# A change to a kernel

A Trainium2 kernel in raw Bass. Each change is traced through the code before it is run; then its result is given, and at the end why.

## The inputs

From the reference program:

~~~python
D_MODEL = 1024
BATCH = 1
SEQ = 256
DEPTH = 1
GRID_W = 64
MEM_LEN = 256
HG_HEADS = 8
HG_DIM = 128
HG_WIDTH = HG_HEADS * HG_DIM
HG_CHUNK = 64
NA_HEADS = 8
NA_DIM = 64
NA_WIDTH = NA_HEADS * NA_DIM
NA_KH = 8
NA_KW = 16
CA_HEADS = 4
CA_DIM = 128
CA_WIDTH = CA_HEADS * CA_DIM
N_BRANCH = 3
D_FF = 2816
CONV_W = 3
EPS = 1e-6
F_FLOOR = 1e-12
MASK_NEG = -1e30
IN_SIZES = (HG_WIDTH,) * 5 + (NA_WIDTH,) * 3 + (CA_WIDTH,) + (D_MODEL,) * N_BRANCH
IN_COLS = sum(IN_SIZES)
DEPTH_2 = 2
N_MIXERS = 2
N_RWKV_LAYERS = (DEPTH_2 + 1) // 2
N_GMLP_LAYERS = DEPTH_2 // 2
N_MEM = 256
RWKV_HEAD = 64
RWKV_HEADS = D_MODEL // RWKV_HEAD
LORA_DECAY = 64
LORA_AAA = 64
LORA_GATE = 160
GN_EPS = 64e-5
GMLP_CHUNK = 128
GMLP_WIDTH = 2 * D_MODEL
GMLP_GROUP_DIM = 128
GMLP_GROUPS = GMLP_WIDTH // GMLP_GROUP_DIM
XATTN_HEADS = 4
XATTN_HEAD_DIM = D_MODEL // XATTN_HEADS
RMS_EPS = 1e-6
_drawn_inputs = setup_inputs
def setup_inputs(seed=0):
    out = dict(first_inputs(seed))
    for name, value in second_inputs(seed + 1).items():
        if name != "x":
            out[name + "_2"] = value
    return out
def setup_inputs(seed=0):
    import zlib
    import numpy as np
    out = dict(_drawn_inputs(seed))
    spreads = {}
    factors = {'norm_mix': 3.487,
     'hg_gnorm': 4.847,
     'na_rpb': 3.557,
     'mem_norm': 8.0,
     'conv_b': 5.129,
     'mem_norm_2': 6.436,
     'xattn_norm_2': 8.0,
     'rwkv_w1_2': 4.467,
     'rwkv_w2_2': 4.595,
     'rwkv_k_k_2': 3.447,
     'rwkv_ln_b_2': 8.0,
     'gmlp_v_norm_2': 6.969,
     'ffn2_norm_2': 3.661,
     'gmlp_b_s_2': 2.883}
    for name, (base, spread) in spreads.items():
        noise = np.random.default_rng([zlib.crc32(name.encode()), seed]).standard_normal(out[name].shape)
        drawn = base * np.exp(spread * noise) if base else spread * noise
        out[name] = __import__('jax').numpy.asarray(drawn.astype(out[name].dtype))
    for name, factor in factors.items():
        out[name] = (out[name] * factor).astype(out[name].dtype)
    return out
~~~

## The kernel

This version passes the check below. Parts that the changes do not touch are left out, as marked.

~~~python
from contextlib import ExitStack
import numpy as np
import concourse.bass as bass
from concourse import mybir
F32 = mybir.dt.float32
F32R = mybir.dt.float32r
I32 = mybir.dt.int32
ALU = mybir.AluOpType
ACT = mybir.ActivationFunctionType
AX = mybir.AxisListType.X
P = 128
D = 1024
KT = D // P
T = 256
# ... lines 15 to 17 left out
FP = KT * T
HG_H, HG_D = 8, 128
NA_H, NA_D, NA_COLS, NA_WIN = 8, 64, 64, 16
CA_H, CA_D = 4, 128
XA_H, XA_D = 4, 256
RW_H, RW_D, CH = 16, 64, 64
NCH = T // CH
GM_W, GM_G = 2048, 16
# ... lines 26 to 36 left out
PARAMS = [
# ... lines 38 to 49 left out
CONSTS = ["ident", "flip", "ones", "head_ones"] + [f"pair{m}" for m in LEVELS] + [f"upper{m}" for m in LEVELS] + [
    "lower1", "strict", "incl", "causal"]
CCOL = {name: 128 * i for i, name in enumerate(CONSTS)}
C_RESET = 128 * len(CONSTS)
C_WINDOW = C_RESET + T
N_CONST = C_WINDOW + NA_COLS
SEGMENTS = [
    ("mem_k", 2, 2), ("mem_v", 2, 2), ("w_in", 40, 40), ("na_o", 4, 2), ("ca_o", 4, 2), ("hg_o", 4, 4),
# ... lines 58 to 62 left out
SEG, BLK = {}, {}
_seg = _blk = 0
for _name, _banks, _blocks in SEGMENTS:
    SEG[_name], BLK[_name] = _seg, _blk
# ... lines 67 to 69 left out
OPERAND = {n: i for i, n in enumerate(
    ["mem", "mix0", "hg", "merged", "ffn0", "ffn1", "rw0", "rw1", "rw2", "rw3", "rw4", "rw5", "lora", "rw_o", "mem2",
     "x0", "ffn2", "ffn3", "mix2", "gm0", "gm1", "x1", "ffn4"])}
RW_ORDER = [0, 1, "b0", "b1", 2, "b2", "b3", 3, "b4", "b5", 4, "b6", "b7", 5, "b8", "b9", "b10", "b11"]
NORM = {n: i for i, n in enumerate(
    ["mem", "mix0", "ffn0", "fin0", "ffn1", "mix1", "mem2", "x0", "ffn2", "ffn3", "mix2", "x1", "ffn4", "fin2"])}
LATE = ("ffn0", "ffn1", "x0", "ffn2", "ffn3", "x1", "ffn4")
PLAIN = {n: i for i, n in enumerate(n for n in NORM if n not in LATE)}
XUP = {n: i for i, n in enumerate(
# ... lines 79 to 88 stand in the diff
""".split()
class Bag:
    pass
class Link:
    def __init__(self, eng, sem):
# ... lines 94 to 103 left out
def build(nc, a):
    ctx = ExitStack()
    with ctx:
# ... lines 107 to 109 left out
        def both(name, pages=1):
            at = -(-nc.sbuf_base // 32) * 32
            plain = sb(name, [P, pages * FP])
            split = [nc.alloc_sbuf_tensor_at(f"{name}_r{i}", [P, FP], F32R, offset=at + 4 * FP * i)[:, :]
                     for i in range(pages)]
            return plain, split
        t.x = sb("x", [P, FP])
        t.h, (t.h_r,) = both("h")
        t.sq, (t.sq_r,) = both("sq")
        t.work, (t.work_r,) = both("work")
# ... lines 120 to 122 left out
        t.pages, t.page_r = both("pages", N_PAGES)
        t.page = [t.pages[:, i * FP:(i + 1) * FP] for i in range(N_PAGES)]
        t.const = sb("const", [P, N_CONST])
# ... lines 126 to 157 left out
def load_program(sp, a, t, s):
    def load(n, slot, first=False):
# ... lines 160 to 163 left out
    sp.dma_start(t.const[:], a.consts).then_inc(s["consts_in"], 16)
# ... lines 165 to 167 left out
        load(n, n, first=True)
    sp.dma_start(t.x[:], a.x_t).then_inc(s["x_in"], 16)
    for row in range(T // NA_COLS):
        part = slice(NA_COLS * (1 - row % 2), NA_COLS * (2 - row % 2))
        dst = t.page[14 + row // 2][part, :].rearrange("p (h r c) -> p h r c", h=NA_H, r=4)
        for h in range(NA_H):
            sp.dma_start(dst[:, h], a.bias_window(h, row)).then_inc(s["bias_in"], 16)
# ... lines 175 to 180 left out
def tensor_program(pe, t, s):
# ... lines 182 to 191 left out
    def bank_free(n):
        if not isinstance(n, int) or n >= BANKS:
            pe.wait_ge(s["u_evac"], n - (BANKS - 1))
    def up_block(n, bank, b, act, name=None):
        bank_free(n)
        for hf in range(2):
            w = piece(b, hf)
            for kk in range(4):
                k = 4 * hf + kk
                operand_part(name, k)
                for j in range(2):
                    cols = slice(kk * 256 + j * P, kk * 256 + (j + 1) * P)
                    mm = split_mm(ps[:, bank, j * T:(j + 1) * T], [x[:, cols] for x in w],
# ... lines 205 to 207 left out
    def token_block(n, bank, b, act, name=None):
        bank_free(n)
        for hf in range(2):
            w = piece(b, hf)
            for kk in range(4):
                k = 4 * hf + kk
                operand_part(name, k)
                for tb in range(TB):
                    mm = split_mm(ps[:, bank, tb * 256:(tb + 1) * 256], [x[:, kk * 256:(kk + 1) * 256] for x in w],
# ... lines 217 to 224 stand in the diff
                for k in range(4):
                    mm = split_mm(ps[:, (SEG[seg] + n) % BANKS, j * T:(j + 1) * T],
                                  [x[:, k * 256 + j * P:k * 256 + (j + 1) * P] for x in w],
                                  [x[:, k * T:(k + 1) * T] for x in act], start=j == 0 and k == 0, stop=k == 3)
            mm.then_inc(s["piece_done"], 1)
    def project(seg, act, first=0, n=4, groups=1, token=False, name=None):
        n0, b0 = SEG[seg] + first, BLK[seg] + first
        body = token_block if token else up_block
        if groups > 1:
            with pe.Fori(0, groups) as i:
                for k in range(n):
                    body(i * n + (n0 + k), (n0 + k) % BANKS, At(i * n + (b0 + k), b0 + k), act)
            return
        for k in range(n):
            body(n0 + k, (n0 + k) % BANKS, b0 + k, act, None if k else name)
# ... lines 240 to 244 left out
    def norm_sum(name):
        for hf in range(2):
            pe.wait_ge(s["norm_part"], 2 * NORM[name] + hf + 1)
            mm = pe.matmul(ps[:, 4, 0:T], cst(t, "ones"), t.work[:, hf * T:(hf + 1) * T], start=hf == 0, stop=hf == 1)
        mm.then_inc(s["norm_sum"], 1)
    norm_parts = (t.sq_r, t.h_r)
    def ffn(f, seg, name):
        n, b = SEG[seg], BLK[seg]
# ... lines 253 to 264 left out
        pe.wait_ge(s["norm_var"], NORM[name] + 1)
        if f == 0:
            pe.wait_ge(s["zero_row"], 1)
# ... lines 268 to 280 left out
        for j in range(KT):
# ... lines 282 to 284 left out
            if j % 2:
                mm.then_inc(s["acc_done"], 1)
        pe.wait_ge(s["acc_done"], 4 * (f + 1))
        pe.sem_inc(s["piece_done"], 2)
    def attention(g0, heads, q, k, v, kcs, dcs, dst_rows, bias=None):
        def scores(g):
            h = g - g0
            if g >= 2:
                pe.wait_ge(s["att_exp"], g - 1)
            for qb in range(TB):
                if bias:
                    pe.matmul(ps[:, 4 + g % 2, qb * 256:(qb + 1) * 256], cst(t, "flip"), bias(h, qb),
                              start=True, stop=False, skip_group_check=True)
                for c in range(kcs):
                    mm = pe.matmul(ps[:, 4 + g % 2, qb * 256:(qb + 1) * 256], q(h, c)[:, qb * P:(qb + 1) * P],
                                   k(h, c), start=c == 0 and not bias, stop=c == kcs - 1, skip_group_check=bool(bias))
            mm.then_inc(s["att_scores"], 1)
        def turn(g):
            pe.wait_ge(s["att_prob"], g + 1)
            if g >= 1:
                pe.wait_ge(s["att_turned_sb"], g)
            for qb in range(TB):
                for mb in range(TB):
                    mm = pe.transpose(ps[:, 6, mb * 256 + qb * P:mb * 256 + (qb + 1) * P],
                                      att_buf(t, g)[:, qb * 256 + mb * P:qb * 256 + (mb + 1) * P], cst(t, "ident"))
            mm.then_inc(s["att_turned"], 1)
        def mix(g):
            h = g - g0
            pe.wait_ge(s["att_turned_sb"], g + 1)
            if g >= 1:
                pe.wait_ge(s["att_low"], g)
            for c in range(dcs):
                for mb in range(TB):
                    mm = pe.matmul(ps[dst_rows(h), 7, c * T:(c + 1) * T], v(h, c, mb),
                                   att_turned(t, g)[:, mb * T:(mb + 1) * T], start=mb == 0, stop=mb == TB - 1)
            mm.then_inc(s["att_out"], 1)
        scores(g0)
        for g in range(g0, g0 + heads):
            if g + 1 < g0 + heads:
                scores(g + 1)
            turn(g)
            mix(g)
    pe.wait_ge(s["consts_in"], 32)
    norm_sum("mem")
    mem_parts = (t.page_r[2], t.page_r[1])
    project("mem_k", mem_parts, n=2, name="mem")
    norm_sum("mix0")
    project("mem_v", mem_parts, n=2, token=True)
    project("w_in", norm_parts, name="mix0")
    project("w_in", norm_parts, first=4, token=True)
# ... lines 335 to 341 stand in the diff
    pr = lambda h: slice(NA_D * (h % 2), NA_D * (h % 2 + 1))
    attention(0, NA_H,
              lambda h, c: t.page[5][pr(h), h // 2 * T:(h // 2 + 1) * T],
              lambda h, c: t.page[5][pr(h), half + h // 2 * T:half + (h // 2 + 1) * T],
              lambda h, c, mb: t.page[6][:, mb * 512 + h * NA_D:mb * 512 + (h + 1) * NA_D],
              1, 1, pr, lambda h, qb: t.page[14 + qb][:, h * 256:(h + 1) * 256])
    whole = lambda h: slice(0, P)
    attention(NA_H, CA_H,
              lambda h, c: t.page[6][:, half + h * T:half + (h + 1) * T],
# ... lines 351 to 361 stand in the diff
        if level == "same":
            queries = t.page[0][:, hh * 1024:(hh + 1) * 1024]
        for j in range(8):
            h, b = j // 2, j % 2
            qb = 1 - b if level == 128 else b
            mm = pe.matmul(ps[:, 4 + 2 * (i % 2) + j // 4, (j % 4) * P:(j % 4 + 1) * P],
                           keys[:, h * T + b * P:h * T + (b + 1) * P], queries[:, h * T + qb * P:h * T + (qb + 1) * P],
                           start=True, stop=True)
        mm.then_inc(s["hg_sc"], 1)
    pe.wait_ge(s["hg_kept"], len(HG_STEPS))
    for h in range(HG_H):
# ... lines 373 to 377 left out
        if h % 2:
            mm.then_inc(s["hg_av"], 1)
    for q in range(4):
        pe.wait_ge(s["hg_sq"], q + 1)
        pe.matmul(ps[:, q, :], cst(t, "ones"), t.page[6][:, q * 512:(q + 1) * 512],
                  start=True, stop=True).then_inc(s["hg_var"], 1)
    project("hg_o", (t.page_r[6], t.page_r[5]), name="hg")
    project("w_out", (t.page_r[11], t.page_r[10]), name="merged")
    ffn(0, "ffn0", "ffn0")
    norm_sum("fin0")
    ffn(1, "ffn1", "ffn1")
    norm_sum("mix1")
    for i, seg in enumerate(("rw_r", "rw_k", "rw_v")):
        project(seg, mix_parts(t, i), name=f"rw{i}")
# ... lines 392 to 395 left out
    first = [[x[k // 4][:, (k % 4) * 256:(k % 4) * 256 + 256] for k in range(KT)] for x in (wh, wl)]
# ... lines 397 to 408 left out
    for which in range(3):
# ... lines 410 to 412 left out
        for j in range(KT):
            out = ps[:, 4 + j // 2, (j % 2) * T:(j % 2 + 1) * T]
            cols = slice(j * P, (j + 1) * P)
# ... lines 416 to 422 left out
        if which == 0:
            mm.then_inc(s["lora_mm"], 1)
        else:
            mm.then_inc(s["piece_done"], which)
    for q in range(4):
        pe.wait_ge(s["rw_kk2"], q + 1)
        if q == 0:
            pe.wait_ge(s["u_evac"], SEG["rw_o"])
# ... lines 431 to 465 left out
    def invert_y(c, lv):
        q, buf = inv_at(c, lv), inv_buf(t, c)
# ... lines 468 to 478 left out
    def invert_z(c, lv):
        q, buf, xt = inv_at(c, lv), inv_buf(t, c), inv_xt(t, c)
# ... lines 481 to 500 left out
        page = base[c // 4]
# ... lines 502 to 505 left out
    pe.wait_ge(s["rw_zero"], 1)
    for n_ in range(NCH):
# ... lines 508 to 524 left out
        for c in range(KT):
            for e in range(2):
                cols = slice(c * P + e * RW_D, c * P + (e + 1) * RW_D)
# ... lines 528 to 532 left out
        if n_ < NCH - 1:
            for c in range(KT):
                out = ps[:, c // 4, (c % 4) * P:(c % 4 + 1) * P]
                cols = slice(c * P, (c + 1) * P)
# ... lines 537 to 540 left out
        if n_ % 2:
            for c in range(KT):
                for e in range(2):
                    out = ps[e * RW_D:(e + 1) * RW_D, 4 + c // 2, (c % 2) * T + b * P:(c % 2) * T + (b + 1) * P]
                    cols = slice(c * P + e * RW_D, c * P + (e + 1) * RW_D)
# ... lines 546 to 564 left out
    def memory_attention(i, name):
# ... lines 566 to 568 left out
        pe.wait_ge(s["u_evac"], SEG[f"xq{i}"] + 4)
# ... lines 570 to 574 left out
        for k in range(4):
            n = SEG[f"xo{i}"] + k
            bank_free(n)
            for hf in range(2):
                w = piece(BLK[f"xo{i}"] + k, hf)
                for kk in range(4):
                    c = 4 * hf + kk
                    if k == 0 and c % 2 == 0:
                        pe.wait_ge(s["att_low"], NA_H + CA_H + XA_H * i + c // 2 + 1)
# ... lines 584 to 608 left out
    for q in range(4):
        n, b = SEG["gm_o"] + q, BLK["gm_o"] + 2 * q
        bank_free(n)
        for k4 in range(4):
            w = piece(b + k4 // 2, k4 % 2)
            for j in range(2):
                for kk in range(4):
# ... lines 616 to 618 left out
                    mm = split_mm(ps[:, n % BANKS, j * T:(j + 1) * T],
                                  [x[:, kk * 256 + j * P:kk * 256 + (j + 1) * P] for x in w],
                                  [t.page_r[first + k // KT][:, k % KT * T:(k % KT + 1) * T] for first in (10, 7)],
# ... lines 622 to 625 left out
    norm_sum("fin2")
class At:
    def __init__(self, number, first):
        self.number, self.first = number, first
# ... lines 630 to 633 left out
def block0(b):
    return b if isinstance(b, int) else b.first
def hidden_parts(t, k):
    return t.page_r[2][:, k * 512:(k + 1) * 512], t.work_r[:, k * 512:(k + 1) * 512]
def mix_parts(t, i):
# ... lines 639 to 645 stand in the diff
def att_turned(t, g):
    return t.page[13][:, 1024 + (g % 2) * 512:1024 + (g % 2 + 1) * 512]
def inv_at(c, lv):
    return c // 2 * 2 * (len(LEVELS) - 1) + 2 * lv + c % 2
def inv_buf(t, c):
    buf = t.sq[:, :] if c % 2 == 0 else t.work[:, :]
    parts = Bag()
    parts.lt, parts.lm, parts.x, parts.y = (buf[:, i:i + 512] for i in range(0, 2048, 512))
# ... lines 654 to 666 left out
def norm_table(t, s):
    x, h, seg = t.x[:, :], t.h[:, :], SEG
    up = lambda n, f: (s["x_up"], 4 * f + 2, 2)
# ... lines 670 to 690 left out
def scalar_program(act, a, t, s):
# ... lines 692 to 705 left out
    def highs(seg, first=0, n=4):
        for k in range(n):
            high(BLK[seg] + first + k)
    def operand_high(name, src, dst, ready, width=512):
        for q in range(4):
            c = slice(q * width, (q + 1) * width)
            ready(q)
            f(dst[:, c], src[:, c], ACT.Copy).then_inc(s["op_high"], 1)
    def norm_squares(name, dst):
        i = NORM[name]
        src, (sem, first, step), _, _ = norms[name]
        if i:
            act.wait_ge(s["norm_part"], 2 * i)
        for hf in range(2):
            act.wait_ge(sem, first + step * hf)
            c = slice(hf * 1024, (hf + 1) * 1024)
            f(dst[:, c], src[:, c], ACT.Square).then_inc(s["norm_sq"], 1)
    def norm_root(name):
        act.wait_ge(s["norm_var"], NORM[name] + 1)
        f(t.rstd[:], t.rstd[:], ACT.Sqrt).then_inc(s["norm_std"], 1)
        if name in OPERAND and name not in LATE:
            operand_high(name, norms[name][3], NORM_HIGH(t, name),
                         lambda q: act.wait_ge(s["norm_out"], KT * PLAIN[name] + 2 * (q + 1)))
# ... lines 729 to 731 left out
    def late_norm(name):
        src, (sem, first, step), gain, _ = norms[name]
        for q in range(4):
            act.wait_ge(sem, first + step // 2 * (q - 1))
            for k in (2 * q, 2 * q + 1):
                c = slice(k * T, (k + 1) * T)
                ins = f(t.sq_r[:, c], src[:, c], ACT.Copy, scale=par(t, gain[0], gain[1] + k))
            ins.then_inc(s["op_high"], 1)
        norm_squares(name, t.page[12])
    def take(n, bank, b, dst, func=ACT.Copy):
        act.wait_ge(s["piece_done"], b * 2 + 2)
        src = ps[:, bank, :]
        if len(dst.shape) == 3:
            src = src.rearrange("p (b c) -> p b c", b=dst.shape[1])
        f(dst, src, func).then_inc(s["u_evac"], 1)
    def take_run(seg, page, first=0, n=4, func=ACT.Copy):
        for k in range(n):
            high(BLK[seg] + first + k)
            take(SEG[seg] + first + k, (SEG[seg] + first + k) % BANKS, BLK[seg] + first + k,
                 page[:, k * 512:(k + 1) * 512], func)
    def take_groups(seg, page0, first, groups, func=ACT.Copy):
        n0, b0 = SEG[seg] + first, BLK[seg] + first
        with act.Fori(0, groups) as i:
            for k in range(4):
                b = At(i * 4 + (b0 + k), b0 + k)
                high(b)
                take(None, (n0 + k) % BANKS, b,
                     t.pages[:, bass.ds(i * FP + (page0 * FP + k * 512), 512)], func)
    def take_tokens(seg, region, width, first=0, n=4, func=ACT.Copy):
        for k in range(n):
# ... lines 762 to 768 stand in the diff
            if g >= 2:
                act.wait_ge(s["att_turned"], g - 1)
            for qb in range(TB):
                src = ps[:, 4 + g % 2, qb * 256:(qb + 1) * 256]
                ins = f(buf[:, qb * 256:(qb + 1) * 256], src, ACT.Exp, bias=t.stat[:, st + 2 + qb:st + 3 + qb],
                        scale=scale, accum_out=t.stat[:, st + 4 + qb:st + 5 + qb])
            ins.then_inc(s["att_exp"], 1)
        exp(g0)
        for g in range(g0, g0 + heads):
            if g + 1 < g0 + heads:
                exp(g + 1)
            act.wait_ge(s["att_turned"], g + 1)
            if g >= 2:
                act.wait_ge(s["att_out"], g - 1)
            f(att_turned(t, g), ps[:, 6, :], ACT.Copy).then_inc(s["att_turned_sb"], 1)
            act.wait_ge(s["att_out"], g + 1)
# ... lines 785 to 790 stand in the diff
    norm("mem")
    norm_squares("mix0", t.sq)
    act.wait_ge(s["lb_zero"], 1)
    f(t.lb[:, 16:32], t.lb[:, 0:16], ACT.Exp).then_inc(s["lb_exp"], 1)
    take_run("mem_k", t.page[10], n=2)
    norm_root("mix0")
    take_tokens("mem_v", t.page[10][:, 1024:2048], 512, n=2)
    take_run("w_in", t.page[0])
    take_tokens("w_in", t.page[1], D, first=4)
    take_groups("w_in", 2, 8, 4)
    take_tokens("w_in", t.page[6][:, 0:1024], 512, first=24, n=2)
    take_run("w_in", t.page[6][:, 1024:2048], first=26, n=2)
    act.wait_ge(s["u_evac"], SEG["w_in"] + 20)
# ... lines 804 to 828 stand in the diff
        f(t.page[5][:, c], ps[:, 4 + q, :], ACT.Copy, scale=HG_D ** -0.5).then_inc(s["hg_o"], 1)
        act.wait_ge(s["hg_o"], q + 1)
        f(t.page[6][:, c], t.page[5][:, c], ACT.Square).then_inc(s["hg_sq"], 1)
    for q in range(4):
        act.wait_ge(s["hg_varsb"], q + 1)
        f(t.page[2][:, q * 512:(q + 1) * 512], t.page[2][:, q * 512:(q + 1) * 512], ACT.Sqrt).then_inc(s["hg_std"], 1)
    operand_high("hg", t.page[5], t.page_r[6], lambda q: act.wait_ge(s["hg_out"], q + 1))
    highs("hg_o")
    operand_high("merged", t.page[10], t.page_r[11], lambda q: act.wait_ge(s["merged"], q + 1))
    highs("w_out")
    def hidden_high(fi, st, k):
        act.wait_ge(s["hidden_made"], st + (fi * FIT + 1))
        f(hidden_parts(t, k)[0], t.work[:, k * 512:(k + 1) * 512], ACT.Copy).then_inc(s["hidden_high"], 1)
# ... lines 842 to 849 left out
        def two_steps(i, first=False):
# ... lines 851 to 869 left out
    def conv_middle(st, tile, k, half):
        act.wait_ge(s["u_evac"], st * 2 + (SEG["ffn0"] + half + 1))
# ... lines 872 to 880 left out
    def conv_gate(st, tile, k, first):
        if not first:
            act.wait_ge(s["hidden_made"], st - 1)
# ... lines 884 to 892 left out
    def swiglu(fi, seg):
        def gate(st, tile, k, first):
# ... lines 895 to 911 left out
    act.wait_ge(s["inner_zero"], 1)
# ... lines 913 to 919 left out
    for which, name in ((0, "rwkv_w0_2"), (1, "rwkv_a0_2")):
        if which:
            act.wait_ge(s["piece_done"], 2 * BLK["lora"] + 4)
        else:
            act.wait_ge(s["lora_mm"], 1)
# ... lines 925 to 932 left out
    for q in range(4):
        c = slice(q * 512, (q + 1) * 512)
        act.wait_ge(s["rw_kk"], q + 1)
        f(t.sq[:, c], t.page[1][:, c], ACT.Square).then_inc(s["rw_kk2"], 1)
# ... lines 937 to 942 left out
    f(t.page[3], t.page[3], ACT.Exp, scale=-RATE).then_inc(s["rw_exp"], 1)
    f(t.page[4], t.page[2], ACT.Exp, scale=RATE).then_inc(s["rw_exp"], 1)
    f(t.page[10], t.page[2], ACT.Exp, scale=-RATE).then_inc(s["rw_exp"], 1)
    for q in range(12):
        dst = (t.page[1], t.page[2], t.page[4])[q // 4]
        b, half = q % 4 // 2, q % 2
        act.wait_ge(s["rw_t"], q + 1)
        f(dst[:, b * D + half * 512:b * D + (half + 1) * 512], ps[:, 4 + q % 4, :], ACT.Copy).then_inc(s["rw_t_sb"], 1)
# ... lines 951 to 955 left out
    for n_ in range(NCH):
        po = slice(CH * (n_ % 2), CH * (n_ % 2 + 1))
        act.wait_ge(s["rw_rhs"], n_ + 1)
        f(t.page[5][po, 512:1024], ps[po, 1, :], ACT.Copy, scale=-1.0).then_inc(s["rw_rhs_sb"], 1)
# ... lines 960 to 968 left out
    for q in range(4):
        c = slice(q * 512, (q + 1) * 512)
        act.wait_ge(s["rw_cent"], q + 1)
        f(t.sq[:, c], t.page[8][:, c], ACT.Square).then_inc(s["rw_sq"], 1)
# ... lines 973 to 976 left out
    operand_high("rw_o", t.page[7], t.page_r[10], lambda q: act.wait_ge(s["rw_out"], q + 1))
# ... lines 978 to 1002 left out
    act.wait_ge(s["u_evac"], SEG["gm_v"] + 8)
# ... lines 1004 to 1006 left out
    act.wait_ge(s["gm_vvar"], 1)
    f(t.stat[:, 18:20], t.stat[:, 18:20], ACT.Sqrt).then_inc(s["gm_vstd"], 1)
    for page in range(2):
# ... lines 1010 to 1015 left out
    act.wait_ge(s["norm_out"], KT * len(PLAIN))
    act.dma_start(a.out, t.h[:, :]).then_inc(s["out_done"], 16)
    act.wait_ge(s["out_done"], 16)
def vector_program(dve, t, s):
# ... lines 1020 to 1022 left out
    ts, tt, stt = dve.tensor_scalar, dve.tensor_tensor, dve.scalar_tensor_tensor
    def low(b):
        b0 = block0(b) + AHEAD
        if isinstance(b, int) and b0 >= N_BLK:
            return
        b = b + AHEAD
        for hf in range(2):
            i = (2 * b0 + hf) % PIECE_SLOTS
            dve.wait_ge(s["high_done"], b * 2 + (hf + 1))
            tt(t.wl[i][:], t.raw[b0 % 2][:, hf * 1024:(hf + 1) * 1024], t.wh[i][:].bitcast(F32),
               ALU.subtract).then_inc(s["low_done"], 1)
    def lows(seg, first=0, n=4):
        for k in range(n):
            low(BLK[seg] + first + k)
    def low_groups(seg, first, groups):
        with dve.Fori(0, groups) as i:
            for k in range(4):
                low(At(i * 4 + (BLK[seg] + first + k), BLK[seg] + first + k))
    def operand_low(name, src, high, dst, width=512):
        for q in range(4):
            c = slice(q * width, (q + 1) * width)
            dve.wait_ge(s["op_high"], 4 * OPERAND[name] + q + 1)
            tt(dst[:, c], src[:, c], high[:, c].bitcast(F32), ALU.subtract).then_inc(s["op_low"], 1)
    def norm_parts(name, squares):
        for hf in range(2):
            dve.wait_ge(s["norm_sq"], 2 * NORM[name] + hf + 1)
            dve.tensor_reduce(t.work[:, hf * T:(hf + 1) * T],
                              squares[:, hf * 1024:(hf + 1) * 1024].rearrange("p (k t) -> p t k", k=4), AX,
                              ALU.add).then_inc(s["norm_part"], 1)
    def norm_variance(name):
        dve.wait_ge(s["norm_sum"], NORM[name] + 1)
        link(ts(t.rstd[:], ps[:, 4, 0:T], 1.0 / D, EPS, ALU.mult, ALU.add))
        dve.reciprocal(t.rstd[:], t.rstd[:]).then_inc(s["norm_var"], 1)
    def norm_scale(name):
        norm_variance(name)
        src, _, gain, dst = norms[name]
        dve.wait_ge(s["norm_std"], NORM[name] + 1)
        for k in range(KT):
            c = slice(k * T, (k + 1) * T)
            stt(dst[:, c], src[:, c], par(t, gain[0], gain[1] + k), t.rstd[:],
                ALU.mult, ALU.mult).then_inc(s["norm_out"], 1)
        if name in OPERAND:
            operand_low(name, dst, NORM_HIGH(t, name), NORM_LOW(t, name))
    def norm(name):
        norm_parts(name, t.sq)
        norm_scale(name)
    def late_norm(name):
        src, _, gain, _ = norms[name]
        for q in range(4):
            dve.wait_ge(s["op_high"], 4 * OPERAND[name] + q + 1)
            for k in (2 * q, 2 * q + 1):
                c = slice(k * T, (k + 1) * T)
                ins = stt(t.h_r[:, c], src[:, c], par(t, gain[0], gain[1] + k), t.sq_r[:, c].bitcast(F32),
                          ALU.mult, ALU.subtract)
            ins.then_inc(s["op_low"], 1)
        norm_parts(name, t.page[12])
# ... lines 1079 to 1081 left out
    def residual(seg, first=0, n=4):
        for k in range(first, first + n):
            n_ = SEG[seg] + k
            low(BLK[seg] + k)
            dve.wait_ge(s["piece_done"], 2 * (BLK[seg] + k) + 2)
            c = slice(k * 512, (k + 1) * 512)
            tt(t.x[:, c], ps[:, n_ % BANKS, :], t.x[:, c], ALU.add).then_inc(s["u_evac"], 1)
    def ffn_residual(f_, scale):
        for q in range(4):
# ... lines 1091 to 1097 stand in the diff
            dve.wait_ge(s["att_scores"], g + 1)
            link(dve.tensor_reduce(t.stat[:, st:st + 2], src, AX, ALU.max))
            ts(t.stat[:, st + 2:st + 4], t.stat[:, st:st + 2], -scale, None,
               ALU.mult).then_inc(s["att_max"], 1)
        def low_out(g):
            lo, hi, high_, low_ = dst(g - g0)
            dve.wait_ge(s["att_high"], g + 1)
            tt(low_, ps[lo:hi, 7, 0:cols], high_.bitcast(F32), ALU.subtract).then_inc(s["att_low"], 1)
        pre(g0)
        for g in range(g0, g0 + heads):
            if g + 1 < g0 + heads:
                pre(g + 1)
            st, buf = (g % 2) * 8, att_buf(t, g)
            dve.wait_ge(s["att_exp"], g + 1)
            link(dve.reciprocal(t.stat[:, st + 6:st + 8], t.stat[:, st + 4:st + 6]))
            for qb in range(TB):
                c = slice(qb * 256, (qb + 1) * 256)
                ins = ts(buf[:, c], buf[:, c], t.stat[:, st + 6 + qb:st + 7 + qb], None, ALU.mult)
# ... lines 1116 to 1121 stand in the diff
    dve.wait_ge(s["consts_in"], 32)
    logits = par(t, "hg_lb_logits", 0, 16)
    tt(t.lb[:, 0:16], logits, logits, ALU.subtract).then_inc(s["lb_zero"], 1)
    norm("mem")
    dve.wait_ge(s["lb_exp"], 1)
# ... lines 1127 to 1130 left out
    link(ts(t.lb[:, 16:32], t.lb[:, 0:16], -1.0, 1.0, ALU.mult, ALU.add))
    norm_parts("mix0", t.sq)
    lows("mem_k", n=2)
    norm_scale("mix0")
    lows("mem_k", 2, 2)
# ... lines 1136 to 1142 stand in the diff
            c = slice(h * T, (h + 1) * T)
            ins = ts(fp[:, c], fp[:, c], t.lb[:, 16 + 8 * d + h:17 + 8 * d + h], t.lb[:, 8 * d + h:8 * d + h + 1],
# ... lines 1145 to 1180 stand in the diff
            dve.wait_ge(s["u_evac"], n + 1)
            if seg == "ca_o":
                link(tt(t.page[10][:, c], t.page[10][:, c], t.work[:, c], ALU.add))
    def expo(i):
        level, hh = HG_STEPS[i]
        if level == "same":
            return
        half = slice(hh * 1024, (hh + 1) * 1024)
        eg, eh = hg_buf(t, i)
        cf, cb = t.page[11][:, half], t.page[12][:, half]
        if i >= 2:
            dve.wait_ge(s["hg_sc"], i - 1)
        if level == 128:
            v = lambda ap: ap.rearrange("p (h c m) -> p h c m", h=4, c=NCH)
            cf, cb, eg, eh = v(cf), v(cb), v(eg), v(eh)
            tf = lambda c: cf[:, :, c, CH - 1:CH].broadcast_to([P, 4, CH])
            tb = lambda c: cb[:, :, c, 0:1].broadcast_to([P, 4, CH])
            tt(eg[:, :, 0], tf(0), cf[:, :, 0], ALU.subtract)
            tt(eg[:, :, 1], tf(1), cf[:, :, 1], ALU.subtract)
            tt(eg[:, :, 2], tb(2), cb[:, :, 2], ALU.subtract)
            link(tt(eg[:, :, 3], tb(3), cb[:, :, 3], ALU.subtract))
            tt(eg[:, :, 0], eg[:, :, 0], tf(1), ALU.add)
            tt(eg[:, :, 3], eg[:, :, 3], tb(2), ALU.add)
            tt(eh[:, :, 0], cb[:, :, 0], tb(1), ALU.add)
            dve.tensor_copy(eh[:, :, 1], cb[:, :, 1])
            dve.tensor_copy(eh[:, :, 2], cf[:, :, 2])
            tt(eh[:, :, 3], cf[:, :, 3], tf(2), ALU.add).then_inc(s["hg_expo"], 1)
            return
        v = lambda ap: ap.rearrange("p (g two m) -> p g two m", two=2, m=level)
        n = 1024 // (2 * level)
        cf, cb, eg, eh = v(cf), v(cb), v(eg), v(eh)
        lastf = cf[:, :, 0, level - 1:level].broadcast_to([P, n, level])
        firstb = cb[:, :, 1, 0:1].broadcast_to([P, n, level])
        tt(eg[:, :, 0], lastf, cf[:, :, 0], ALU.subtract)
        tt(eg[:, :, 1], firstb, cb[:, :, 1], ALU.subtract)
        if level == CH:
            dve.tensor_copy(eh[:, :, 0], cb[:, :, 0])
            dve.tensor_copy(eh[:, :, 1], cf[:, :, 1]).then_inc(s["hg_expo"], 1)
        else:
            tt(eh[:, :, 0], cb[:, :, 0], firstb, ALU.subtract)
            tt(eh[:, :, 1], cf[:, :, 1], lastf, ALU.subtract).then_inc(s["hg_expo"], 1)
    def decayed(i):
        level, hh = HG_STEPS[i]
        half = slice(hh * 1024, (hh + 1) * 1024)
        eg, eh = hg_buf(t, i)
        if level == "same":
            dve.wait_ge(s["hg_sc"], i - 1)
# ... lines 1228 to 1238 stand in the diff
        bank = 4 + 2 * (i % 2)
        dve.wait_ge(s["hg_sc"], i + 1)
        if level in (64, 128):
            dst = t.page[14 if level == 64 else 15][:, half]
            dve.tensor_copy(dst.rearrange("p (a c) -> p a c", a=2), ps[:, bank:bank + 2, :]).then_inc(s["hg_kept"], 1)
        else:
            mask = cst(t, "ident" if level == "same" else f"pair{level}").bitcast(I32)
            dve.copy_predicated(t.page[14][:, half].rearrange("p (n c) -> p n c", n=8),
                                mask.unsqueeze(1).broadcast_to([P, 8, P]),
                                ps[:, bank:bank + 2, :].rearrange("p a (n c) -> p (a n) c", c=P)).then_inc(s["hg_kept"], 1)
    dve.wait_ge(s["hg_silu"], 2)
    expo(0)
    for i in range(len(HG_STEPS)):
        if i + 1 < len(HG_STEPS):
            expo(i + 1)
        decayed(i)
# ... lines 1255 to 1260 stand in the diff
        dve.wait_ge(s["hg_var"], q + 1)
        link(ts(t.page[2][:, c], ps[:, q, :], 1.0 / HG_D, EPS, ALU.mult, ALU.add))
        dve.reciprocal(t.page[2][:, c], t.page[2][:, c]).then_inc(s["hg_varsb"], 1)
    for q in range(4):
        c = slice(q * 512, (q + 1) * 512)
        dve.wait_ge(s["hg_std"], q + 1)
        link(tt(t.page[5][:, c], t.page[5][:, c], t.page[2][:, c], ALU.mult))
        stt(t.page[5][:, c], t.page[5][:, c], par(t, "hg_gnorm"), t.page[4][:, c],
            ALU.mult, ALU.mult).then_inc(s["hg_out"], 1)
    operand_low("hg", t.page[5], t.page_r[6], t.page_r[5])
    for k in range(4):
        n = SEG["hg_o"] + k
        c = slice(k * 512, (k + 1) * 512)
        low(BLK["hg_o"] + k)
        dve.wait_ge(s["piece_done"], 2 * (BLK["hg_o"] + k) + 2)
        tt(t.work[:, c], ps[:, n % BANKS, :], t.page[7][:, c], ALU.mult).then_inc(s["u_evac"], 1)
        dve.wait_ge(s["u_evac"], n + 1)
        tt(t.page[10][:, c], t.page[10][:, c], t.work[:, c], ALU.add).then_inc(s["merged"], 1)
    operand_low("merged", t.page[10], t.page_r[11], t.page_r[10])
    residual("w_out")
    def hidden(fi, st, k, make):
# ... lines 1282 to 1284 left out
        dve.wait_ge(s["hidden_high"], st + (fi * FIT + 1))
        high_, low_ = hidden_parts(t, k)
        tt(low_, t.work[:, k * 512:(k + 1) * 512], high_.bitcast(F32), ALU.subtract).then_inc(s["hidden_ready"], 1)
    def ffn(fi, seg, early, step, links):
# ... lines 1289 to 1292 left out
        dve.wait_ge(s["norm_std"], NORM[seg] + 1)
# ... lines 1294 to 1317 left out
    def conv_scale(st, k, half):
        dve.wait_ge(s["piece_done"], 2 * BLK["ffn0"] + 2 + 2 * half if isinstance(st, int) and st == 0
                    else st * 6 + (2 * BLK["ffn0"] + 2 * half))
        scaled(t.page[13][:, k * 1024 + half * 512:k * 1024 + (half + 1) * 512],
               ps[:, (SEG["ffn0"] + 2 * k + half) % BANKS, :].rearrange("p (n t) -> p n t", n=2),
               2).then_inc(s["u_evac"], 1)
    def conv_taps(st, tile, k, half):
        dve.wait_ge(s["conv_mid"], st * 2 + (half + 1))
# ... lines 1326 to 1334 left out
    def conv_step(st, tile, k):
# ... lines 1336 to 1340 left out
        hidden(0, st, k, lambda out: tt(out, t.page[k][:, 0:512], t.page[k][:, 512:1024],
                                        ALU.mult).then_inc(s["hidden_made"], 1))
# ... lines 1343 to 1345 left out
    def swiglu(fi, seg):
# ... lines 1347 to 1352 left out
        def step(st, tile, k):
            gate = t.work[:, 1024 + k * 512:1536 + k * 512]
            dve.wait_ge(s["gate_ready"], st + ((fi - 1) * FIT + 1))
            link(scaled(gate, gate.rearrange("p (n t) -> p n t", n=2), 2))
            def make(out):
                dve.wait_ge(s["piece_done"], 2 * b + 4 if isinstance(st, int) and st == 0 else st * 6 + (2 * b + 2))
                tt(out, ps[:, (n0 + 2 * k + 1) % BANKS, :], gate, ALU.mult).then_inc(s["hidden_made"], 1)
                dve.wait_ge(s["hidden_made"], st + (fi * FIT + 1))
                dve.sem_inc(s["u_evac"], 2)
# ... lines 1362 to 1366 left out
    dve.wait_ge(s["norm_out"], KT * (PLAIN["mix1"] + 1))
# ... lines 1368 to 1371 left out
    dve.memset(t.work[0:64, T:2 * T], 0.0).then_inc(s["inner_zero"], 1)
# ... lines 1373 to 1388 left out
    dve.wait_ge(s["u_evac"], SEG["rw_o"])
# ... lines 1390 to 1437 left out
    def chunk_matrices(c):
        buf, xt = inv_buf(t, c), inv_xt(t, c)
# ... lines 1440 to 1452 left out
    for c0 in range(0, KT, 2):
        chunk_matrices(c0)
        chunk_matrices(c0 + 1)
        for lv in range(len(LEVELS) - 1):
            for c in (c0, c0 + 1):
                buf, xt = inv_buf(t, c), inv_xt(t, c)
# ... lines 1459 to 1463 left out
    dve.memset(t.page[6][:, 0:1024], 0.0).then_inc(s["rw_zero"], 1)
# ... lines 1465 to 1480 left out
    for q in range(4):
        c = slice(q * 512, (q + 1) * 512)
        dve.wait_ge(s["rw_mean"], q + 1)
        stt(t.page[8][:, c], ps[:, q, :], -1.0 / RW_D, t.page[8][:, c], ALU.mult, ALU.add).then_inc(s["rw_cent"], 1)
# ... lines 1485 to 1507 left out
    def memory_attention(i):
# ... lines 1509 to 1511 left out
        dve.wait_ge(s["norm_std"], NORM[f"x{i}"] + 1)
        for k in range(4):
# ... lines 1514 to 1516 left out
            scaled(t.page[0][:, k * 512:(k + 1) * 512],
                   ps[:, (SEG[f"xq{i}"] + k) % BANKS, :].rearrange("p (n t) -> p n t", n=2),
                   2).then_inc(s["u_evac"], 1)
# ... lines 1520 to 1527 left out
    cols = lambda ap: ap.rearrange("p (g c) -> p g c", g=GM_G)
# ... lines 1529 to 1534 left out
    dve.reciprocal(t.stat[:, 18:20], t.stat[:, 18:20]).then_inc(s["gm_vvar"], 1)
# ... lines 1536 to 1539 left out
    for q in range(8):
# ... lines 1541 to 1543 left out
        ins = tt(tmp.rearrange("p (g b c) -> p g b c", g=2, b=2),
                 ps[:, 4 + q % 2, :].rearrange("p (g b c) -> p g b c", g=2, b=2),
                 bias.unsqueeze(2).broadcast_to([P, 2, 2, P]), ALU.add)
        link(ins)
        tt(t.pages[:, 7 * FP + q * 512:7 * FP + (q + 1) * 512], tmp, t.pages[:, q * 512:(q + 1) * 512],
           ALU.mult).then_inc(s["gm_mixed"], 1)
    for page in range(2):
        operand_low(f"gm{page}", t.page[7 + page], t.page_r[10 + page], t.page_r[7 + page])
    for q in range(4):
        c = slice(q * 512, (q + 1) * 512)
        lows("gm_o", 2 * q, 2)
        dve.wait_ge(s["piece_done"], 2 * (BLK["gm_o"] + 2 * q) + 4)
        tt(t.x[:, c], ps[:, (SEG["gm_o"] + q) % BANKS, :], t.x[:, c], ALU.add).then_inc(s["u_evac"], 1)
# ... lines 1557 to 1559 left out
def pool_program(pool, t, s):
    pool.memset(t.zrow[:], 0.0).then_inc(s["zero_row"], 1)
    pool.wait_ge(s["consts_in"], 32)
    pool.wait_ge(s["bias_in"], 16 * 4 * NA_H)
    for page in (14, 15):
        table = t.page[page].rearrange("p (n c) -> p n c", c=NA_COLS)
        window = t.const[:, C_WINDOW:C_WINDOW + NA_COLS].unsqueeze(1).broadcast_to([P, 32, NA_COLS])
# ... lines 1567 to 1572 stand in the diff
                q, buf = inv_at(c, lv), inv_buf(t, c)
                if lv == 0:
                    pool.wait_ge(s["rw_m_sb"], 3 * c + 1)
                else:
                    pool.wait_ge(s["rw_y"], q - 1)
                m = LEVELS[len(LEVELS) - 2 - lv]
                v = lambda ap: ap.rearrange("p (n c) -> p n c", c=P)
                pool.tensor_tensor(v(buf.lm), v(buf.lt), cst(t, f"upper{m}").unsqueeze(1).broadcast_to([P, 4, P]),
# ... lines 1581 to 1607 left out
def k_blocks(w, cols=256):
# ... lines 1609 to 1652 left out
def param_table(i):
    cols = [i[name].reshape(-1, P).T for name, _ in PARAMS]
# ... lines 1655 to 1684 left out
~~~

## The check

Each version is built for the chip and then run in the instruction-level simulator with its race detector on. The run must end, and the outputs must be finite and agree with the reference within bounds. A version can fail by a data race, a semaphore race, a deadlock, NaN or inf, wrong values, a read of memory that it has not written, or a refusal by the build. The simulator fills memory that was never written with NaN and refuses most reads of bytes that still belong to an earlier tile.

## Change 1, to the kernel above

~~~diff
--- before.py
+++ after.py
@@ -79,10 +79,10 @@
     ["w_out", "ffn0", "ffn1", "rw_o", "xo0", "ffn2", "ffn3", "gm_o", "xo1", "ffn4"])}
 SEM_NAMES = """
 consts_in x_in mem_in mem2_in bias_in rows_in out_done piece_done high_done low_done op_high op_low u_evac
-att_low zero_row inner_zero hidden_made hidden_high att_high norm_sq norm_part acc_done norm_sum norm_var norm_std norm_out x_up
+att_low zero_row inner_zero hidden_made hidden_high att_high att_gates norm_sq norm_part acc_done norm_sum norm_var norm_std norm_out x_up
 gate_ready gate_scaled hidden_ready conv_mid gelu_ready dve_chain pool_chain att_scores att_max att_exp att_prob
 att_turned att_turned_sb att_out lb_zero lb_exp bias_ready conv_done hg_sig hg_silu hg_floor hg_log rw_kk
-rw_zero lora_mm gm_vvar hg_expo hg_exp hg_gh hg_sc hg_kept hg_av hg_o hg_sq hg_var hg_varsb hg_std hg_out
+rw_zero lora_mm gm_vvar hg_expo hg_exp hg_gh hg_keys hg_sc hg_kept hg_av hg_o hg_sq hg_var hg_varsb hg_std hg_out
 merged lora_mid lora_out rw_mix rw_act rw_kk2 rw_kksum rw_kkvar rw_bonus_in rw_bonus_sum rw_cum rw_exp rw_dec
 rw_t rw_t_sb rw_m rw_m_sb rw_lm rw_y rw_y_sb rw_z rw_z_sb rw_rhs rw_rhs_sb rw_u rw_u_sb rw_ds rw_s rw_yt
 rw_yt_sb rw_mean rw_cent rw_sq rw_var rw_varsb rw_std rw_out gm_vnorm gm_vstd gm_vout gm_mask gm_mix gm_mixed
@@ -217,8 +217,8 @@
                                   [x[:, k * T + tb * P:k * T + (tb + 1) * P] for x in act],
                                   start=hf == 0 and tb == 0 and kk == 0, stop=k == KT - 1, weights_move=True)
             mm.then_inc(s["piece_done"], 1)
-    def half_project(seg, act):
-        for n in range(4):
+    def half_project(seg, act, first):
+        for n in range(first, first + 2):
             bank_free(SEG[seg] + n)
             w = piece(BLK[seg] + n // 2, n % 2)
             for j in range(2):
@@ -335,7 +335,7 @@
     project("w_in", norm_parts, first=8, groups=4)
     project("w_in", norm_parts, first=24, n=2, token=True)
     project("w_in", norm_parts, first=26, n=2)
-    project("w_in", norm_parts, first=28, groups=3)
+    project("w_in", norm_parts, first=28)
     half = FP // 2
     pe.wait_ge(s["u_evac"], SEG["w_in"] + 28)
     pe.wait_ge(s["bias_ready"], 2)
@@ -351,11 +351,17 @@
               lambda h, c: t.page[10][:, h * T:(h + 1) * T],
               lambda h, c, mb: t.page[10][:, half + mb * 512 + h * CA_D:half + mb * 512 + (h + 1) * CA_D],
               1, 1, whole)
-    pe.wait_ge(s["att_low"], NA_H + CA_H)
-    half_project("na_o", (t.sq_r[:, 0:half], t.h_r[:, 0:half]))
-    half_project("ca_o", (t.sq_r[:, half:FP], t.h_r[:, half:FP]))
     for i, (level, hh) in enumerate(HG_STEPS):
+        if i < 8:
+            project("w_in", norm_parts, first=32 + i, n=1)
+        elif i < 12:
+            if i == 8:
+                pe.wait_ge(s["att_low"], NA_H + CA_H)
+            out = (t.work_r if i < 10 else t.page_r[5])
+            half_project("na_o" if i < 10 else "ca_o", (out[:, 0:half], out[:, half:FP]), i % 2 * 2)
         pe.wait_ge(s["hg_gh"], i + 1)
+        if level != "same":
+            pe.wait_ge(s["hg_keys"], i + 1)
         if i >= 2:
             pe.wait_ge(s["hg_kept"], i - 1)
         keys, queries = hg_buf(t, i)
@@ -639,7 +645,7 @@
     return t.page_r[10 + i], t.page_r[1 + i]
 HG_STEPS = [(level, hh) for level in (64, *LEVELS, 128, "same") for hh in range(2)]
 def hg_buf(t, i):
-    buf = t.page[13] if i % 2 == 0 else t.sq[:, :]
+    buf = t.page[13] if i % 2 == 0 else t.page[6]
     return buf[:, 1024:2048], buf[:, 0:1024]
 def att_buf(t, g):
     return t.page[13][:, (g % 2) * 512:(g % 2 + 1) * 512]
@@ -762,7 +768,7 @@
             high(BLK[seg] + first + k)
             dst = region.rearrange("p (b c) -> p b c", b=TB)[:, :, k * 256:(k + 1) * 256]
             take(SEG[seg] + first + k, (SEG[seg] + first + k) % BANKS, BLK[seg] + first + k, dst, func)
-    def attention(g0, heads, scale, cols, dst):
+    def attention(g0, heads, scale, cols, dst, chores=()):
         def exp(g):
             buf, st = att_buf(t, g), (g % 2) * 8
             act.wait_ge(s["att_max"], g + 1)
@@ -785,6 +791,8 @@
             out = dst(g - g0)
             rows = slice(out[0], out[1])
             f(out[2], ps[rows, 7, 0:cols], ACT.Copy).then_inc(s["att_high"], 1)
+            if g - g0 < len(chores):
+                chores[g - g0]()
     act.wait_ge(s["consts_in"], 32)
     for b in range(-AHEAD, 0):
         high(b)
@@ -804,25 +812,32 @@
     for src, dst in ((2, 11), (3, 12)):
         f(t.page[dst], t.page[src], ACT.Sigmoid).then_inc(s["hg_sig"], 1)
         f(t.page[src], t.page[src], ACT.Sigmoid, scale=-1.0).then_inc(s["hg_sig"], 1)
-    take_groups("w_in", 7, 28, 3, ACT.Sigmoid)
+    take_run("w_in", t.page[7], first=28, func=ACT.Sigmoid)
     f(t.page[0], t.page[0], ACT.Silu).then_inc(s["hg_silu"], 1)
     f(t.page[4], t.page[4], ACT.Silu).then_inc(s["hg_silu"], 1)
-    for i in range(2):
+    def forget_log(i):
         act.wait_ge(s["hg_floor"], i + 1)
         f(t.page[11 + i], t.page[11 + i], ACT.Ln).then_inc(s["hg_log"], 1)
     def na_dst(h):
         lo = NA_D * (h % 2)
-        return lo, lo + NA_D, t.sq_r[lo:lo + NA_D, h // 2 * T:(h // 2 + 1) * T]
-    attention(0, NA_H, NA_D ** -0.5, T, na_dst)
-    attention(NA_H, CA_H, CA_D ** -0.5, T, lambda h: (0, P, t.sq_r[:, 1024 + h * T:1024 + (h + 1) * T]))
-    highs("na_o", n=2)
-    highs("ca_o", n=2)
+        return lo, lo + NA_D, t.work_r[lo:lo + NA_D, h // 2 * T:(h // 2 + 1) * T]
+    wait_a_head = lambda: None
+    attention(0, NA_H, NA_D ** -0.5, T, na_dst,
+              (wait_a_head, lambda: forget_log(0), wait_a_head, lambda: forget_log(1)))
+    attention(NA_H, CA_H, CA_D ** -0.5, T, lambda h: (0, P, t.page_r[5][:, h * T:(h + 1) * T]))
     for i, (level, hh) in enumerate(HG_STEPS):
-        if level == "same":
-            continue
-        act.wait_ge(s["hg_expo"], i + 1)
-        buf = t.page[13] if i % 2 == 0 else t.sq[:, :]
-        f(buf, buf, ACT.Exp).then_inc(s["hg_exp"], 1)
+        if level != "same":
+            act.wait_ge(s["hg_expo"], i + 1)
+            buf = t.page[13] if i % 2 == 0 else t.page[6]
+            f(buf, buf, ACT.Exp).then_inc(s["hg_exp"], 1)
+        if i < 8:
+            take_run("w_in", t.page[8 + i // 4][:, i % 4 * 512:], first=32 + i, n=1)
+        elif i < 12:
+            highs("na_o" if i < 10 else "ca_o", i % 2, 1)
+        if i == 7:
+            act.wait_ge(s["u_evac"], SEG["w_in"] + 40)
+            for page in (8, 9):
+                f(t.page[page], t.page[page], ACT.Sigmoid).then_inc(s["att_gates"], 1)
     for q in range(4):
         c = slice(q * 512, (q + 1) * 512)
         act.wait_ge(s["hg_av"], q + 1)
@@ -1091,7 +1106,7 @@
             c = slice(q * 512, (q + 1) * 512)
             dve.wait_ge(s["acc_done"], 4 * f_ + q + 1)
             stt(t.x[:, c], ps[:, 4 + q, :], scale, t.x[:, c], ALU.mult, ALU.add).then_inc(s["x_up"], 1)
-    def attention(g0, heads, scale, cols, dst):
+    def attention(g0, heads, scale, cols, dst, chores=()):
         def pre(g):
             st = (g % 2) * 8
             src = ps[:, 4 + g % 2, :].rearrange("p (b m) -> p b m", b=TB)
@@ -1116,6 +1131,8 @@
             ins.then_inc(s["att_prob"], 1)
             if g > g0:
                 low_out(g - 1)
+            if g - g0 < len(chores):
+                chores[g - g0]()
         low_out(g0 + heads - 1)
     for b in range(-AHEAD, 0):
         low(b)
@@ -1136,7 +1153,8 @@
     lows("w_in", n=8)
     low_groups("w_in", 8, 4)
     lows("w_in", 24, 4)
-    for d in range(2):
+    reset = t.const[:, C_RESET:C_RESET + T]
+    def forget(d):
         dve.wait_ge(s["hg_sig"], 2 * d + 1)
         fp = t.page[11 + d]
         for h in range(HG_H):
@@ -1145,36 +1163,37 @@
                      ALU.mult, ALU.add)
         link(ins)
         ts(fp, fp, F_FLOOR, None, ALU.max).then_inc(s["hg_floor"], 1)
+    def keys(d):
         dve.wait_ge(s["hg_sig"], 2 * d + 2)
         kp = t.page[2 + d]
         for h in range(HG_H):
             c = slice(h * T, (h + 1) * T)
             ins = ts(kp[:, c], kp[:, c], t.lb[:, 16 + 8 * d + h:17 + 8 * d + h], None, ALU.mult)
         link(ins)
-    low_groups("w_in", 28, 3)
-    reset = t.const[:, C_RESET:C_RESET + T]
-    for d in range(2):
+    def running(d, half):
         dve.wait_ge(s["hg_log"], d + 1)
-        for h in range(HG_H):
+        for h in range(4 * half, 4 * half + 4):
             c = t.page[11 + d][:, h * T:(h + 1) * T]
             if d:
                 c = c[:, ::-1]
             ins = dve.tensor_tensor_scan(c, reset, c, 0.0, ALU.mult, ALU.add)
         link(ins)
+    lows("w_in", 28, 4)
     def na_dst(h):
-        lo, c = NA_D * (h % 2), slice(h // 2 * T, (h // 2 + 1) * T)
-        return lo, lo + NA_D, t.sq_r[lo:lo + NA_D, c], t.h_r[lo:lo + NA_D, c]
+        lo, c = NA_D * (h % 2), h // 2 * T
+        return (lo, lo + NA_D, t.work_r[lo:lo + NA_D, c:c + T], t.work_r[lo:lo + NA_D, 1024 + c:1024 + c + T])
     def ca_dst(h):
-        c = slice(1024 + h * T, 1024 + (h + 1) * T)
-        return 0, P, t.sq_r[:, c], t.h_r[:, c]
-    attention(0, NA_H, NA_D ** -0.5, T, na_dst)
+        return 0, P, t.page_r[5][:, h * T:(h + 1) * T], t.page_r[5][:, 1024 + h * T:1024 + (h + 1) * T]
+    attention(0, NA_H, NA_D ** -0.5, T, na_dst,
+              (lambda: forget(0), lambda: keys(0), lambda: forget(1), lambda: keys(1),
+               lambda: running(0, 0), lambda: running(0, 1), lambda: running(1, 0), lambda: running(1, 1)))
     attention(NA_H, CA_H, CA_D ** -0.5, T, ca_dst)
-    for seg, gate in (("na_o", 8), ("ca_o", 9)):
-        for k in range(4):
+    def gated(m):
+        seg, gate = (("na_o", 8), ("ca_o", 9))[m // 2]
+        dve.wait_ge(s["att_gates"], m // 2 + 1)
+        for k in (m % 2 * 2, m % 2 * 2 + 1):
             n = SEG[seg] + k
             c = slice(k * 512, (k + 1) * 512)
-            if k % 2 == 0:
-                low(BLK[seg] + k // 2)
             dve.wait_ge(s["piece_done"], 2 * BLK[seg] + k + 1)
             dst = t.page[10] if seg == "na_o" else t.work
             tt(dst[:, c], ps[:, n % BANKS, :], t.page[gate][:, c], ALU.mult).then_inc(s["u_evac"], 1)
@@ -1228,11 +1247,7 @@
             tt(eg, t.page[2][:, half], t.page[3][:, half], ALU.add).then_inc(s["hg_gh"], 1)
             return
         dve.wait_ge(s["hg_exp"], i + 1)
-        v = lambda ap: ap.rearrange("p (g two m) -> p g two m", two=2, m=level)
-        tt(eh, eh, t.page[0][:, half], ALU.mult)
-        eg = v(eg)
-        tt(eg[:, :, 0], eg[:, :, 0], v(t.page[2][:, half])[:, :, 0], ALU.mult)
-        tt(eg[:, :, 1], eg[:, :, 1], v(t.page[3][:, half])[:, :, 1], ALU.mult).then_inc(s["hg_gh"], 1)
+        tt(eh, eh, t.page[0][:, half], ALU.mult).then_inc(s["hg_gh"], 1)
     def keep(i):
         level, hh = HG_STEPS[i]
         half = slice(hh * 1024, (hh + 1) * 1024)
@@ -1255,6 +1270,12 @@
         if i:
             keep(i - 1)
             dve.wait_ge(s["hg_kept"], i)
+        if i < 8:
+            lows("w_in", 32 + i, 1)
+        elif i < 12:
+            lows("na_o" if i < 10 else "ca_o", i % 2, 1)
+        if 9 <= i < 13:
+            gated(i - 9)
     keep(len(HG_STEPS) - 1)
     for q in range(4):
         c = slice(q * 512, (q + 1) * 512)
@@ -1567,6 +1588,15 @@
         pool.tensor_tensor(table, table, window, ALU.add).then_inc(s["pool_chain"], 1)
         pool.wait_ge(s["pool_chain"], page - 13)
         pool.tensor_scalar(t.page[page], t.page[page], NA_D ** 0.5, None, ALU.mult).then_inc(s["bias_ready"], 1)
+    for i, (level, hh) in enumerate(HG_STEPS):
+        if level == "same":
+            continue
+        half = slice(hh * 1024, (hh + 1) * 1024)
+        v = lambda ap: ap.rearrange("p (g two m) -> p g two m", two=2, m=level)
+        eg = v(hg_buf(t, i)[0])
+        pool.wait_ge(s["hg_exp"], i + 1)
+        pool.tensor_tensor(eg[:, :, 0], eg[:, :, 0], v(t.page[2][:, half])[:, :, 0], ALU.mult)
+        pool.tensor_tensor(eg[:, :, 1], eg[:, :, 1], v(t.page[3][:, half])[:, :, 1], ALU.mult).then_inc(s["hg_keys"], 1)
     for c0 in range(0, KT, 2):
         for lv in range(len(LEVELS) - 1):
             for c in (c0, c0 + 1):
~~~

### Trace

1. Hunks in order.
- Semaphores `att_gates` and `hg_keys` are added.
- `half_project` takes `first` and does two of four n.
- PE: `project("w_in", ..., first=28, groups=3)` becomes four blocks. Blocks 32..39, `na_o` and `ca_o` move into the HG loop (banks 0-3), and the `att_low` wait moves to i=8. A `hg_keys` wait is added.
- `hg_buf` odd: `t.sq` becomes page 6.
- ACT: chores are added. NA output goes to `work_r`, CA output to `page_r[5]`. Gates are taken raw, then Sigmoid on pages 8, 9.
- DVE: forget/keys/running become chores, `gated(m)` runs at i=9..12, and the eg products leave `decayed`.
- Pool: eg products on page 13/6.

2. Do blocks 32..39 still find their operand? `norm_parts = (t.sq_r, t.h_r)`. The old writers of sq and h here were `na_dst`, `ca_dst` and odd `hg_buf`. All three now name work, page 5 or page 6, so sq and h keep the normed mix0 through PE step 7.

3. Does work suit the NA output? Its last printed reader before is `norm_sum("mix0")`, on PE. ACT writes head 0 into `work_r` only after `att_out` 1, a later matmul, and the Trainium skill's TensorE page says matmuls complete in program order. Highs lie in columns 0..1023, lows at `1024 + c`. `half_project` receives `(out[:, 0:half], out[:, half:FP])` with half 1024: the same split. Head 7 has lo 64, c 768, inside both halves.

4. Page 5 holds NA q and k. The first CA write, at g=8, follows `att_out` 9, behind all NA scores on PE. Columns for h=3 are 768..1023 and 1792..2047. PE reads them at i=10, 11. The next printed writer is the ACT copy after `hg_av`, behind PE's `hg_kept` wait. Closed.

5. Page 6 holds NA v and CA q; `expo(1)` writes it with no `hg_sc` wait. Is CA attention over? DVE issues expo(1) after `low_out(11)`, which waits `att_high` 12, which ACT posts after `att_out` 12. All scores and mixes are complete. At the far end ACT's Square into page 6 waits `hg_av` and `hg_o`, behind step 17's score reads on PE.

6. Without the early `att_low` wait, can PE run into attention's banks? Step 0 projects block 32 into bank 36 % 4 = 0 if BANKS is 4, as the bank 4-7 use suggests (its line is left out). Scores at step 0 use banks 4, 5 behind `hg_gh` 1, and step 1 uses 6, 7 behind `hg_gh` 2. Both come from DVE after `low_out(11)`. Bank 7 has then been read by ACT and DVE.

7. Chores: DVE g=0 runs `forget(0)` (`hg_sig` 1, posts `hg_floor` 1). ACT's `forget_log(0)` runs after head 1's high, and `forget_log(1)` after head 3's needs `hg_floor` 2, posted at DVE g=2. `running(0,0)` at g=4 waits `hg_log` 1, `running(1,0)` at g=6 waits 2. Every wait looks back at an earlier head, so no cycle. `hg_sig` is posted in order page 11, 2, 12, 3: forget(1) waits 3, keys(1) waits 4. The scan halves cover heads 0..3 and 4..7, and each ends in `link`.

8. Interleaved weights, possible deadlock. ACT step i: exp i, `high(32+i)`, take 32+i. DVE step i: expo(i+1), decayed(i), keep(i-1), `low(32+i)`. PE step i: project 32+i, then scores i. `low` makes block b + AHEAD, and `lows("w_in", 28, 4)` before attention covers block 32 if AHEAD is at least 1; AHEAD's value is left out, but the preload `range(-AHEAD, 0)` implies it. i=0: PE projects at once, ACT takes after exp(0), DVE's low follows ACT's high. i=5: expo(6) waits `hg_sc` 5, PE step 4, which needs `hg_gh` 5 from DVE step 4 and `hg_kept` 3, from DVE step 4's keep(3). ACT's take of 37 needs PE step 5's project, behind scores 4; those need exp 4, already issued. i=17: no weights, and `keep` follows as before. The block sequence 28..39, na_o 0, 1, ca_o 0, 1 is the same on ACT and DVE. `high`'s own waits are left out; the printed pairing of high(b) before take(b) is retained.

9. Counts. SEG is 4 for w_in, 44 for na_o, 48 for ca_o. Step 8 does n=44, 45 needing `u_evac` 41, 42; step 10 does 48, 49 needing 45, 46. Those come from gated(0) at DVE i=9, after keep(8) and PE step 8. gated(0) needs `att_gates` 1, which ACT posts after `u_evac` 44. So DVE increments of `u_evac` cannot stand in for missing ACT ones, and ordering between engines holds. Step 11 needs 48, from gated(1) at i=10, whose pieces come from PE step 9. gated(3) runs at i=12, before PE passes `hg_kept` at the end. No cycle, no ambiguous wait.

10. `piece_done`: gated waits `2 * BLK + k + 1`; half_project posts one per n, pieces (0,0), (0,1), (1,0), (1,1). They agree. gated(2) overwrites work at DVE i=11 after ca_o pieces, behind na_o's reads on PE. It reads page 10 after its own `u_evac` wait. Page 10's mem K and V were last read in CA attention.

11. Gates: i//4 and `i % 4 * 512` tile pages 8 and 9 exactly; at i=3 the slice 1536: is 512 wide. Sigmoid in place waits `u_evac` 44, so the copies have landed. Page 7 takes blocks 28..31.

12. Pool products: SBUF fp32 only, legal for GpSimd. It waits `hg_exp` i+1; `keys` ended in `link` before `hg_expo`, so pages 2, 3 are ready. DVE writes eh in columns 0..1023, Pool eg in 1024..2047: disjoint. At level 128 the view has g=4; at level 1, g=512. Only the second product posts `hg_keys`. Could the first be unfinished? Each core takes instructions in order by the Trainium skill's GPSIMD page, and completion needs all eight cores, so the second's completion covers the first. The two write disjoint columns and read nothing of each other. The reuse by expo(i+2) waits `hg_sc` i+1, behind PE's `hg_keys` wait. Steps 16, 17 post none, and PE skips the wait for "same". The later inversion loop on Pool is only delayed.

13. Weighing: no fault was found. The riskiest new access is Pool's write of eg beside PE's read, closed by `pe.wait_ge(s["hg_keys"], i + 1)`; next is `expo(1)` into page 6, closed by `dve.wait_ge(s["att_high"], g + 1)` in `low_out`. The residue is the left-out `high`, AHEAD and PIECE_SLOTS lines. The forecast is a pass.

Verdict before the run: it passes the check (chance of passing: 86 in 100).

### Result

The version passed the check.

## Why change 1 passed

A near version failed with a semaphore race:

~~~text
SemaphoreRace: Pool (I-16208) increments semaphore 156:hg_gh from 3 to 4 and is not ordered after PE (I-1648)'s wait for it >= 2, which can be met by DVE (I-13207) (incremented it to 1) and also by this update: on hardware the wait may pass after either.
~~~

From that version to this one:

~~~diff
--- before.py
+++ after.py
@@ -83,5 +83,5 @@
 gate_ready gate_scaled hidden_ready conv_mid gelu_ready dve_chain pool_chain att_scores att_max att_exp att_prob
 att_turned att_turned_sb att_out lb_zero lb_exp bias_ready conv_done hg_sig hg_silu hg_floor hg_log rw_kk
-rw_zero lora_mm gm_vvar hg_expo hg_exp hg_gh hg_sc hg_kept hg_av hg_o hg_sq hg_var hg_varsb hg_std hg_out
+rw_zero lora_mm gm_vvar hg_expo hg_exp hg_gh hg_keys hg_sc hg_kept hg_av hg_o hg_sq hg_var hg_varsb hg_std hg_out
 merged lora_mid lora_out rw_mix rw_act rw_kk2 rw_kksum rw_kkvar rw_bonus_in rw_bonus_sum rw_cum rw_exp rw_dec
 rw_t rw_t_sb rw_m rw_m_sb rw_lm rw_y rw_y_sb rw_z rw_z_sb rw_rhs rw_rhs_sb rw_u rw_u_sb rw_ds rw_s rw_yt
@@ -360,5 +360,7 @@
             out = (t.work_r if i < 10 else t.page_r[5])
             half_project("na_o" if i < 10 else "ca_o", (out[:, 0:half], out[:, half:FP]), i % 2 * 2)
-        pe.wait_ge(s["hg_gh"], 2 * (i + 1))
+        pe.wait_ge(s["hg_gh"], i + 1)
+        if level != "same":
+            pe.wait_ge(s["hg_keys"], i + 1)
         if i >= 2:
             pe.wait_ge(s["hg_kept"], i - 1)
@@ -1243,5 +1245,5 @@
         if level == "same":
             dve.wait_ge(s["hg_sc"], i - 1)
-            tt(eg, t.page[2][:, half], t.page[3][:, half], ALU.add).then_inc(s["hg_gh"], 2)
+            tt(eg, t.page[2][:, half], t.page[3][:, half], ALU.add).then_inc(s["hg_gh"], 1)
             return
         dve.wait_ge(s["hg_exp"], i + 1)
@@ -1595,5 +1597,5 @@
         pool.wait_ge(s["hg_exp"], i + 1)
         pool.tensor_tensor(eg[:, :, 0], eg[:, :, 0], v(t.page[2][:, half])[:, :, 0], ALU.mult)
-        pool.tensor_tensor(eg[:, :, 1], eg[:, :, 1], v(t.page[3][:, half])[:, :, 1], ALU.mult).then_inc(s["hg_gh"], 1)
+        pool.tensor_tensor(eg[:, :, 1], eg[:, :, 1], v(t.page[3][:, half])[:, :, 1], ALU.mult).then_inc(s["hg_keys"], 1)
     for c0 in range(0, KT, 2):
         for lv in range(len(LEVELS) - 1):
~~~

The riskiest place is the split of one step's operand between two engines. DVE now makes the queries (`tt(eh, eh, t.page[0][:, half], ALU.mult)`) and Pool the keys, and PE reads both. Pool waits only for `hg_exp` i + 1. DVE issues `expo(i + 1)` before `decayed(i)`, so exp 1 on ACT, and with it Pool's step 1, can finish before DVE's `decayed(0)`.

In the near version both engines raised `hg_gh` and PE waited for `2 * (i + 1)`. For step 0 the value 2 could then be Pool's steps 0 and 1, with the queries not yet multiplied. The message says this: Pool's update from 3 to 4, likely step 1's, is not ordered after PE's wait for 2, which DVE's increment to 1 and also Pool's can help to meet.

Here Pool posts `hg_keys`, DVE alone posts `hg_gh`, and PE waits for i + 1 on each. One engine feeds each count in order, so value i + 1 means that engine's step i. The "same" steps have no Pool half, so PE skips `hg_keys` there; DVE's increment is 1, as at every other step. The rule, that a wait on a count fed by two producers does not prove both when an increment it does not count can also meet it in place of one it counts, and is ordered neither after the wait nor after the increments it counts, fits the message.

On a chip. No chip run of this version is shown, and a pass in the simulator leaves that open.

The trace in hindsight. The forecast was right. Step 12, with the `hg_keys` wait named in step 13, decided it. It did not ask why keys and queries need separate counts, the very point on which the near version failed.

Step 8 is false where it says "hg_kept 3, from DVE step 4's keep(3)": keep(0) posts 1, so 3 comes from keep(2), in DVE step 3. That is earlier, so the deadlock argument still holds.

Steps 5 and 8 take 17 as the last step, and step 12 numbers "same" as steps 16 and 17 and uses level 1; all of this rests on the unprinted LEVELS. Steps 6 and 9 take BANKS as 4, and step 8 takes AHEAD as at least 1, also unprinted. The pass settles the doubts about `high`, AHEAD and PIECE_SLOTS for the simulator only.

To carry over. When part of a step's work moves to a second engine and the consumer waits on a summed count, check whether either producer can run a step ahead of the other; if it can, give each producer its own semaphore and wait, or order its next increment after the wait or after the increments that the wait counts.
